# A change to a kernel

A Trainium2 kernel in raw Bass. Each change is traced through the code before it is run; then its result is given, and at the end why.

## The inputs

From the reference program:

~~~python
D_MODEL = 1024
BATCH = 1
SEQ = 512
DEPTH = 2
HEAD_DIM = 64
N_EVEN = (DEPTH + 1) // 2
N_ODD = DEPTH // 2
NORM_EPS = 1e-6
D_FF = ((8 * D_MODEL // 3 + 255) // 256) * 256
POOL_WINDOWS = (2, 4, 8, 16)
POOL_GROUPS = len(POOL_WINDOWS)
POOL_WIDTH = D_MODEL // 4
POOL_GC = POOL_WIDTH // POOL_GROUPS
ATTN_Q_HEADS = (3 * D_MODEL // 4) // HEAD_DIM
ATTN_KV_HEADS = ATTN_Q_HEADS // 3
GQA_GROUP = ATTN_Q_HEADS // ATTN_KV_HEADS
WINDOW = 128
ATTN_BLOCK = 128
ROPE_THETA = 10000.0
EVEN_IN = POOL_WIDTH + (ATTN_Q_HEADS + 2 * ATTN_KV_HEADS) * HEAD_DIM
EVEN_MIX = POOL_WIDTH + ATTN_Q_HEADS * HEAD_DIM
CONV_CH = D_MODEL // 2
CONV_K = 31
SSM_INNER = D_MODEL
SSM_HEAD_DIM = 64
SSM_HEADS = SSM_INNER // SSM_HEAD_DIM
SSM_GROUPS = 4
SSM_STATE = 128
SSM_CONV = 4
SSM_CHUNK = 128
SSM_XBC = SSM_INNER + 2 * SSM_GROUPS * SSM_STATE
ODD_IN = 2 * CONV_CH + SSM_INNER + SSM_XBC + 2 * SSM_HEADS
ODD_MIX = CONV_CH + SSM_INNER
GRID_W = 64
Q_BLOCK = 128
EPS = 1e-6
def setup_inputs(seed=0):
    out = dict(first_inputs(seed))
    for name, value in second_inputs(seed + 1).items():
        if name != "x":
            out[name + "_2"] = value
    return out
def setup_inputs(seed=0):
    import zlib
    import numpy as np
    out = dict(_drawn_inputs(seed))
    spreads = {}
    factors = {'ev_sink': 8.0,
     'cv_ln_b': 4.383,
     'ssm_conv_b': 2.782,
     'q_norm_g_2': 7.412,
     'k_norm_g_2': 7.501,
     'q_a_norm_g_2': 5.779}
    for name, (base, spread) in spreads.items():
        noise = np.random.default_rng([zlib.crc32(name.encode()), seed]).standard_normal(out[name].shape)
        drawn = base * np.exp(spread * noise) if base else spread * noise
        out[name] = jnp.asarray(drawn.astype(out[name].dtype))
    for name, factor in factors.items():
        out[name] = (out[name] * factor).astype(out[name].dtype)
    return out
~~~

## The kernel

This version passes the check below. Parts that the changes do not touch are left out, as marked.

~~~python
from contextlib import ExitStack
import concourse.bass as bass
import numpy as np
from concourse import mybir
P = 128
S = 512
D = 1024
KD = D // P
F = 2816
NF = F // P
EPS = 1e-6
RING = 4
AHEAD = 3
OPEN = 3
DOWN = (8, 8, 6)
ACCS = 4
STAT, SPREAD = 4, 5
SCORES, TURNED, HEADS = 4, 6, 7
F2 = 4096
NH = F2 // 2 // P
HD = 64
# ... lines 22 to 28 left out
CONV_K, CONV_T = 31, 4
SSM_K = 4
SH, SG, SN = 16, 4, 128
ODD_LINS = 2 * CONV_T + 16 + 1 + 8
LOG_TERMS = 7
QR, KR = 3, 2
RAWS = 5
QK = 96
# ... lines 37 to 40 left out
class Counts:
    def __init__(self):
        self.blocks = 0
        self.tiles = 0
        self.hidden = 0
        self.sums = 0
        self.squares = 0
        self.norms = 0
        self.xr = 0
        self.xn = 0
# ... lines 51 to 53 left out
    def at(self, name):
        return self.marks.get(name, 0)
    def copy(self):
        k = Counts()
        k.blocks, k.tiles, k.hidden, k.sums, k.squares = self.blocks, self.tiles, self.hidden, self.sums, self.squares
        k.norms, k.xr, k.xn, k.units, k.heads = self.norms, self.xr, self.xn, self.units, self.heads
        k.marks = dict(self.marks)
        return k
    def add(self, name, n):
        self.marks[name] = self.at(name) + n
class Chain:
    def __init__(self, eng, sem):
        self.eng, self.sem, self.n = eng, sem, 0
    def step(self, ins):
        self.n += 1
        ins.then_inc(self.sem, 1)
        return self.n
    def link(self, ins):
        self.eng.wait_ge(self.sem, self.step(ins))
def build(nc, t, stop=99):
    with ExitStack() as ctx:
        def sb(name, shape, dt=F32):
            return ctx.enter_context(nc.sbuf_tensor(name, shape, dt))
        def sem(name):
            return ctx.enter_context(nc.semaphore(name))
        def over(under, *tensors):
            with ExitStack() as same:
                return [same.enter_context(nc.sbuf_tensor(name, shape, dt)) for name, shape, dt in tensors]
# ... lines 82 to 84 left out
        xh = sb("xh", [P, KD, S], F32R)
        xl = sb("xl", [P, KD, S], F32R)
# ... lines 87 to 89 left out
        ident = sb("ident", [P, P])
        meancol = sb("meancol", [P, 6])
        gains = sb("gains", [P, 20, KD])
        stat = sb("stat", [P, 2, 48])
        red = sb("red", [P, 3, 8])
        sq = sb("sq", [P, 2, S])
        sqsum = sb("sqsum", [P, S])
        tmp = sb("tmp", [P, 2, S])
        work = sb("work", [P, 6, S])
        factor = sqsum[:]
        sig, h = work[:, 0:2, :], work[:, 2:4, :]
        pbuf, ptb, raw = work[:, 0:3, :], work[:, 3:5, :], work[:, 4:6, :]
        o_e = work[:].rearrange("p a b -> p (a b)")[:, 0:1920].rearrange("p (a b) -> p a b", a=3)
        BF16 = mybir.dt.bfloat16
        e_tab, e_wg, e_small, e_nsink, e_pw, e_u, e_a, e_qk, e_v, m_hi, m_lo = over(
            "hh", ("e_tab", [P, 2560], F32), ("e_wg", [P, 2, P], F32), ("e_small", [P, 14], F32),
            ("e_nsink", [P, 12], F32), ("e_pw", [P, 2, S], F32), ("e_u", [P, 2, S + 16], F32),
            ("e_a", [P, 2, S + 16], F32), ("e_qk", [P, 8, S], F32), ("e_v", [P, 2, S], F32),
# ... lines 108 to 120 stand in the diff
        b_tab, b_small, c_hi, c_lo, b_qk, b_va, krot, _, b_q, b_k, b_vb = over(
            "hh", *tab2, *head2, *mid2, ("b_q", [P, 8, S], F32), ("b_k", [P, 8, S], F32), ("b_vb", [P, 4, S], F32))
        (ya_hi, ya_lo, _, yb_hi, yb_lo, mm_hi, mm_lo) = over(
            "hh", *[(n + "_", s, d) for n, s, d in tab2], ("ya_hi", [P, 4, S], F32R), ("ya_lo", [P, 4, S], F32R),
# ... lines 125 to 128 left out
        hh = sb("hh", [P, NF, S], F32R)
        hl = sb("hl", [P, NF, S], F32R)
        bank = [ctx.enter_context(nc.psum_tensor(f"bank{i}", [P, S], F32)) for i in range(8)]
# ... lines 132 to 134 left out
        w_rounded, w_rest = sem("w_rounded"), sem("w_rest")
        blocks_done, acc_drained = sem("blocks_done"), sem("acc_drained")
        silu_done, hh_done, hl_done = sem("silu_done"), sem("hh_done"), sem("hl_done")
        y_squared, sum_used = sem("y_squared"), sem("sum_used")
        dve_step, act_step = sem("dve_step"), sem("act_step")
        x_ready, x_squared = sem("x_ready"), sem("x_squared")
        squares_added = sem("squares_added")
        squares_summed, std_ready = sem("squares_summed"), sem("std_ready")
        h_ready = sem("h_ready")
        rstd_ready, spread_ready = sem("rstd_ready"), sem("spread_ready")
        xn_ready, xh_ready, xl_ready = sem("xn_ready"), sem("xh_ready"), sem("xl_ready")
        stored = sem("stored")
        side_done, raw_copied, rotated = sem("side_done"), sem("raw_copied"), sem("rotated")
        tables_loaded, odd_loaded = sem("tables_loaded"), sem("odd_loaded")
        pooled, pool_rounded, pool_split = sem("pooled"), sem("pool_rounded"), sem("pool_split")
        scores_ready, rowmax_ready, probs_ready = sem("scores_ready"), sem("rowmax_ready"), sem("probs_ready")
# ... lines 151 to 157 stand in the diff
        decays_spread, exps_ready, weighted = sem("decays_spread"), sem("exps_ready"), sem("weighted")
        scanned, pair_read, gated = sem("scanned"), sem("pair_read"), sem("gated")
        up_done, kr_copied, rstd2_ready, cn_ready = sem("up_done"), sem("kr_copied"), sem("rstd2_ready"), sem("cn_ready")
        gate_ready, merged, merged_rounded, merged_split = (sem(n) for n in ("gate_ready", "merged", "merged_rounded", "merged_split"))
# ... lines 162 to 164 left out
        def rest_done(g):
            return RING + g + 1
# ... lines 167 to 170 left out
        def acc_free(n):
            return n + 1
        def drained(n):
            return ACCS + n + 1
# ... lines 175 to 182 left out
        def round_ahead(act, g):
            g += AHEAD
            if g < len(widths):
                round_block(act, g, g % RING, g // RING, widths[g])
        def rest_block(pool, g, slot, width):
            pool.wait_ge(w_rounded, g + 1)
            pool.tensor_tensor(w_lo[:, slot, 0:width], w_raw[:, slot, 0:width],
                               w_hi[:, slot, 0:width].bitcast(F32), ALU.subtract).then_inc(w_rest, 1)
        def products(pe, out, slot, hi, lo, first, last):
            for k in range(len(hi)):
                wh, wl = w_hi[:, slot, k * P:(k + 1) * P], w_lo[:, slot, k * P:(k + 1) * P]
                pe.matmul(out, wh, hi[k], start=first and k == 0, stop=False)
# ... lines 195 to 214 stand in the diff
            dve.wait_ge(spread_ready, c.norms + 1)
        def post_pe(pe, c):
            pe.wait_ge(sum_used, 2 + c.sums)
            sum_squares(pe, sqsum, True)
            spread(pe, c)
# ... lines 220 to 258 left out
        def pre_act(act, c, gain):
# ... lines 260 to 265 left out
            for k in range(KD):
                if c.xr:
                    act.wait_ge(x_ready, c.xr - KD + k + 1)
                act.activation(xh[:, k, :], x[:, k, :], ACT.Copy, scale=gains[:, gain, k:k + 1]).then_inc(xh_ready, 1)
                square(act, c, k, x)
            std(act, c, 1)
        def square(act, c, k, src):
# ... lines 273 to 280 stand in the diff
                pool.tensor_tensor(sqsum[:], sq[:, 0, :] if k == 1 else sqsum[:], sq[:, k % 2, :], ALU.add)\
                    .then_inc(squares_added, 1)
        def pre_pool(pool, c):
            for j in range(RING):
                rest_block(pool, c.blocks + j, (c.blocks + j) % RING, 1024)
            add_squares(pool, c)
        def part(pe, out, slot, k, hi, lo, first, last):
            wh, wl = w_hi[:, slot, k * P:(k + 1) * P], w_lo[:, slot, k * P:(k + 1) * P]
            pe.matmul(out, wh, hi, start=first, stop=False)
            pe.matmul(out, wh, lo, start=False, stop=False)
            return pe.matmul(out, wl, hi, start=False, stop=last)
        def pre_pe(pe, c):
            B, T = c.blocks, c.tiles
# ... lines 294 to 296 left out
            for k in range(KD):
                pe.wait_ge(xl_ready, c.xn + k + 1)
                for j in range(OPEN):
                    mm = part(pe, bank[(T + j) % ACCS][:], (B + j) % RING, k, xh[:, k, :], xl[:, k, :], k == 0, k == KD - 1)
# ... lines 301 to 316 left out
        def norm_pe(pe, c):
            pe.wait_ge(squares_added, c.at("added") + KD - 1)
            sum_squares(pe, sqsum, True)
            spread(pe, c)
        def norm_act(act, c, src, ready):
            for k in range(KD):
                ready(k)
                square(act, c, k, src)
            std(act, c, 1)
            for k in range(KD):
                act.wait_ge(xn_ready, c.at("xnr") + k + 1)
                act.activation(xh[:, k, :], tmp[:, k % 2, :], ACT.Copy).then_inc(xh_ready, 1)
# ... lines 329 to 358 left out
        def ffn_sp(sp, c, i):
            B = c.blocks
# ... lines 361 to 370 left out
        def ffn_pool(pool, c, i):
            B = c.blocks
# ... lines 373 to 379 left out
        def ffn_pe(pe, c, i):
            B, T = c.blocks, c.tiles
# ... lines 382 to 399 left out
        def ffn_act(act, c, i):
            B, T, H = c.blocks, c.tiles, c.hidden
# ... lines 402 to 420 left out
        def ffn_dve(dve, ch, c, i):
            B, T, H = c.blocks, c.tiles, c.hidden
# ... lines 423 to 463 left out
        def xs_of(hi, lo, n, first=0):
            return [hi[:, first + k, :] for k in range(n)], [lo[:, first + k, :] for k in range(n)]
# ... lines 466 to 470 left out
        def project(pe, c, tile, parts):
            pe.wait_ge(acc_drained, acc_free(tile))
            for b, (hi, lo) in enumerate(parts):
                products(pe, bank[tile % ACCS][:], take_block(pe, c), hi, lo, b == 0, b == len(parts) - 1)
        def project_values(pe, c, tile):
            pe.wait_ge(acc_drained, acc_free(tile))
            slot = take_block(pe, c)
            for n in range(4):
                out, tok = bank[tile % ACCS][:, n * P:(n + 1) * P], slice(n * P, (n + 1) * P)
                for k in range(KD):
# ... lines 481 to 483 left out
                    mm = pe.matmul(out, xl[:, k, tok], wh, start=False, stop=k == KD - 1)
            mm.then_inc(blocks_done, 1)
        def scale_values(dve, out, src):
            dve.tensor_tensor(out.rearrange("p (n v) -> p n v", v=P), src.rearrange("p (n v) -> p n v", v=P),
                              stat[:, 1, 0:4].unsqueeze(2).broadcast_to([P, 4, P]), ALU.mult).then_inc(acc_drained, 1)
        def y_begin(dve, ch):
            ch.link(dve.memset(sqsum[:], 0.0))
# ... lines 491 to 500 stand in the diff
            for m in range(KD):
                dve.wait_ge(blocks_done, block_done(g0 + nblk * m + nblk - 1))
                dve.tensor_copy(y[:, m, :], bank[(c.tiles + m) % ACCS][:]).then_inc(acc_drained, 1)
# ... lines 504 to 507 left out
        def attend_pe(pe, c, units):
            n = len(units)
            for s in range(n + 3):
# ... lines 511 to 516 left out
                if 0 <= s - 2 < n:
# ... lines 518 to 521 left out
                    for j in range(len(u["v"])):
                        mm = pe.transpose(bank[TURNED][:, j * P:(j + 1) * P], pbuf[:, g % 3, j * P:(j + 1) * P],
                                          ident[:])
                    mm.then_inc(probs_turned, 1)
                if 0 <= s - 3 < n:
# ... lines 527 to 531 left out
                    for j, v in enumerate(u["v"]):
                        mm = pe.matmul(bank[HEADS][u["half"], u["n"] * P:(u["n"] + 1) * P], v,
# ... lines 534 to 567 left out
                    dve.tensor_tensor(u["lo"], bank[HEADS][u["half"], :], u["hi"].bitcast(F32), ALU.subtract)\
# ... lines 569 to 597 left out
        NB = S // P
# ... lines 599 to 678 left out
        def even_dve(dve, ch, c):
# ... lines 680 to 685 left out
            for n, (kind, i) in enumerate(EVEN_ORDER):
# ... lines 687 to 722 left out
                else:
                    dve.wait_ge(blocks_done, block_done(c.blocks + 10 + i))
                    scale_values(dve, e_v[:, i, :], src)
            dve.wait_ge(acc_drained, drained(c.tiles + len(EVEN_ORDER) - 1))
# ... lines 727 to 729 left out
            k.tiles, k.sums = c.tiles + len(EVEN_ORDER), c.sums
            out_dve(dve, ch, k, 1, c.blocks + 12, y)
# ... lines 732 to 737 stand in the diff
            for m in range(KD):
                for b, nk in enumerate((8, 4)):
                    n = 2 * m + b
                    load(sp, g + n, (g + n) % RING, t["od_out"][m][:, b * 1024:b * 1024 + nk * P])
# ... lines 742 to 761 stand in the diff
            return [(head, st) for head in range(SH) for st in range(4)]
        def odd_pe(pe, c):
            k = c.copy()
            k.blocks += OPEN + 1
            for n in range(OPEN + 1, LAST):
                project(pe, k, c.tiles + n, [xs_of(xh, xl, KD)])
            T = c.tiles + LAST
            pe.wait_ge(acc_drained, acc_free(T))
            pe.wait_ge(steps_ready, 1)
            for n in range(4):
                tok = slice(n * P, (n + 1) * P)
# ... lines 773 to 781 stand in the diff
                n, half = j // 2, j % 2
                for q in range(4):
# ... lines 784 to 802 stand in the diff
                if s == 0 or (s % 16 == 12 and s < 60):
                    grp = 0 if s == 0 else s // 16 + 1
                    if grp < SG:
                        for st in range(4):
                            q = grp * 4 + st
                            if q >= 2:
# ... lines 809 to 814 stand in the diff
                        pe.wait_ge(exps_ready, s - 1)
# ... lines 816 to 822 stand in the diff
                    mm.then_inc(decays_spread, 1)
                if 0 <= s - 2 < n:
# ... lines 825 to 831 left out
                    e = o_e[:, (s - 2) % 3, :]
                    pe.matmul(out[half, st * P:S], o_xf[:, st, cols], e[:, 0:wide], start=st == 0, stop=False,
# ... lines 834 to 846 stand in the diff
            act.dma_start(o_small[:], t["od_small"]).then_inc(odd_loaded, 16)
            act.wait_ge(odd_loaded, 32)
            act.activation(o_a[:, 0:1], o_small[0:32, ALOG:ALOG + 1], ACT.Exp).then_inc(a_ready, 1)
            B, T = c.blocks, c.tiles
            for n in range(LAST):
# ... lines 852 to 858 left out
                elif 2 * CONV_T <= n < 2 * CONV_T + 16:
                    i = n - 2 * CONV_T
                    dst = (o_x[:, i, :] if i < 8 else o_b[:, i - 8, :] if i < 12 else o_c[:, i - 12, :])
                    act.wait_ge(xbc_convolved, i + 1)
                    act.activation(dst, tmp[:, i % 2, :], ACT.Silu).then_inc(xbc_done, 1)
                elif n == 2 * CONV_T + 16:
                    act.wait_ge(dt_arg, 1)
                    act.activation(work[0:32, 3, :], work[0:32, 3, :], ACT.Exp).then_inc(dt_exp, 1)
                elif n > 2 * CONV_T + 16:
# ... lines 868 to 889 stand in the diff
                    act.wait_ge(scanned, s - 2)
                wide = S - st * P
                act.activation(o_e[:, s % 3, 0:wide], bank[4 + 2 * (s % 2)][:, st * P:S], ACT.Exp,
# ... lines 893 to 904 stand in the diff
            ch.link(dve.tensor_copy(o_mask[:, 0, :], o_tab[:, MASK_F:MASK_F + P]))
            ch.link(dve.tensor_copy(o_mask[:, 1, :], o_tab[:, MASK_B:MASK_B + P]))
# ... lines 907 to 928 stand in the diff
                if n < 2 * CONV_T:
                    i = n // 2
                    dst = work[:, i % 2, :] if n % 2 else o_g[:, i, :]
                    dve.tensor_tensor(dst, src[:], factor, ALU.mult).then_inc(acc_drained, 1)
# ... lines 933 to 936 left out
                if n < 2 * CONV_T + 16:
# ... lines 938 to 941 left out
                    def w(j):
                        return o_small[:, SW + i * SSM_K + j:SW + i * SSM_K + j + 1]
                    src = work[:, 2 + i % 2, :]
                    dve.tensor_tensor(src, bank[(T + n) % ACCS][:], factor, ALU.mult).then_inc(acc_drained, 1)
                    tap()
# ... lines 947 to 953 stand in the diff
                        if j < 3:
                            at = ch.step(ins)
# ... lines 956 to 977 stand in the diff
                    ch.link(dve.memset(Dq, 1.0))
                    ch.link(dve.tensor_tensor_scan(C, Dq, Bq, 0.0, ALU.mult, ALU.add))
# ... lines 980 to 990 stand in the diff
            k = c.copy()
            T2, side = T + LAST, c.at("side")
# ... lines 993 to 1000 stand in the diff
                src = bank[(T2 + 1 + j) % ACCS][:].rearrange("p (h d) -> p h d", d=HD)
                dve.wait_ge(side_done, side + 2 + j)
                for d, dst in enumerate((o_xf, o_xb)):
                    step = o_dt[:, n, d * SH + 8 * half:d * SH + 8 * half + 8].unsqueeze(2).broadcast_to([P, 8, HD])
# ... lines 1005 to 1032 stand in the diff
                        for st in range(4):
                            dve.wait_ge(cb_summed, grp * 4 + st + 1)
                            dve.tensor_copy(o_cb[:, grp % 2, st, :], bank[st % 2][:]).then_inc(cb_copied, 1)
# ... lines 1036 to 1045 left out
                if s - 3 >= 0 and (s - 3) % 8 == 7:
                    j = (s - 3) // 8
                    dve.wait_ge(scanned, s - 2)
                    dve.scalar_tensor_tensor(out=o_x[:, j, :], in0=o_x[:, j, :], scalar=o_small[:, DS + j:DS + j + 1],
# ... lines 1050 to 1056 stand in the diff
        COS_A, SIN_A, COS_B, SIN_B, ROT_A, ROT_B = 0, S, 2 * S, 3 * S, 4 * S, 4 * S + P
        NORMS2 = [("qk", i) for i in range(RAWS)] + [("cq", i) for i in range(QR)] + [("kv", i) for i in range(KR)]
        LINS2 = NORMS2 + [("kr", 0), ("va", 0)]
        SIDES2 = ([("spread", i) for i in range(RAWS)] + [("spread", RAWS), ("spread", RAWS + 1), ("rotkr", 0)]
# ... lines 1061 to 1073 left out
        def latent_units():
            return [dict(q=b_q[0:QK, head, n * P:(n + 1) * P], k=b_k[0:QK, head, :], keys=S, mask=None, n=n, half=half,
                         v=[b_vb[:, head // 2, m * P + half.start:m * P + half.stop] for m in range(4)], hi=yb_hi[half, head // 2, :],
                         lo=yb_lo[half, head // 2, :])
# ... lines 1078 to 1117 left out
        def mix2_pe(pe, c):
# ... lines 1119 to 1121 left out
            def sums(i):
                pe.wait_ge(x_squared, c.at("sq") + i + 1)
                col = stat_cols(norm_group(i))
                for n in range(4):
                    src = sq[:, i % 2, n * P:(n + 1) * P]
                    if i < RAWS:
                        mm = pe.matmul(bank[STAT][:, col.start + 2 * n:col.start + 2 * n + 2], src, meancol[:, 4:6],
# ... lines 1129 to 1300 left out
        def mix2_dve(dve, ch, c):
            T, B, L = c.tiles, c.blocks, c.at("tables")
# ... lines 1303 to 1416 left out
        def ffn2_pe(pe, c):
            B, T = c.blocks, c.tiles
# ... lines 1419 to 1436 left out
        def ffn2_act(act, c):
            B, T, H = c.blocks, c.tiles, c.hidden
# ... lines 1439 to 1469 left out
        def ffn2_dve(dve, ch, c):
            B, T, H = c.blocks, c.tiles, c.hidden
# ... lines 1472 to 1498 left out
        for kind, _ in PHASES:
# ... lines 1500 to 1645 left out
def rotation(n, width, first=0):
# ... lines 1647 to 1653 left out
    row, col = np.repeat(np.arange(S // 64), 64).astype(f), np.tile(np.arange(64), S // 64).astype(f)
# ... lines 1655 to 1746 left out
~~~

## The check

Each version is built for the chip and then run in the instruction-level simulator with its race detector on. The run must end, and the outputs must be finite and agree with the reference within bounds. A version can fail by a data race, a semaphore race, a deadlock, NaN or inf, wrong values, a read of memory that it has not written, or a refusal by the build. The simulator fills memory that was never written with NaN and refuses most reads of bytes that still belong to an earlier tile.

## Change 1, to the kernel above

~~~diff
--- before.py
+++ after.py
@@ -108,13 +108,15 @@
             ("m_hi", [P, KD, S], F32R), ("m_lo", [P, KD, S], F32R))
         odd_fixed = [("o_tab", [P, 2 + 2 * P], F32), ("o_small", [P, 234], F32), ("o_a", [32, 2], F32),
                      ("o_r", [32, S], F32), ("o_dt", [P, 4, 32], F32), ("o_nr", [P, 4, 32], F32),
-                     ("o_mask", [P, 2, P], BF16), ("identb", [P, P], BF16), ("o_x", [P, KD, S], F32),
-                     ("o_b", [P, SG, S], F32), ("o_c", [P, SG, S], F32), ("g_hi", [P, CONV_T, S], F32R),
-                     ("g_lo", [P, CONV_T, S], F32R)]
-        o_tab, o_small, o_a, o_r, o_dt, o_nr, o_mask, identb, o_x, o_b, o_c, g_hi, g_lo, o_z, o_g, o_cv = over(
-            "hh", *odd_fixed, ("o_z", [P, KD, S], F32), ("o_g", [P, CONV_T, S], F32), ("o_cv", [P, CONV_T, S], F32))
-        o_y, o_cb = over("hh", *[(n + "_", s, d) for n, s, d in odd_fixed], ("o_y", [P, KD, S], F32),
-                         ("o_cb", [P, 2, 4, S], F32))[-2:]
+                     ("o_mask", [P, 2, P], BF16), ("identb", [P, P], BF16), ("o_r3", [96, S], BF16), ("o_part", [32, S], BF16),
+                     ("o_pick", [96, 32], BF16), ("o_x", [P, KD, S], F32), ("o_b", [P, SG, S], F32),
+                     ("o_c", [P, SG, S], F32)]
+        o_tab, o_small, o_a, o_r, o_dt, o_nr, o_mask, identb, o_r3, o_part, o_pick, o_x, o_b, o_c, g_hi, g_lo, o_z, o_g, o_cv = over(
+            "hh", *odd_fixed, ("g_hi", [P, CONV_T, S], F32R), ("g_lo", [P, CONV_T, S], F32R),
+            ("o_z", [P, KD, S], F32), ("o_g", [P, CONV_T, S], F32), ("o_cv", [P, CONV_T, S], F32))
+        o_cb, o_y = over("hh", *[(n + "_", s, d) for n, s, d in odd_fixed], ("o_cb", [P, 2, 4, S], F32),
+                         ("o_y", [P, KD, S], F32))[-2:]
+        o_sum = work[:, 4, :]
         tab2 = [("b_tab", [P, 4 * S + 2 * P], F32), ("b_small", [P, 24], F32)]
         head2 = [("c_hi", [P, QR + KR, S], F32R), ("c_lo", [P, QR + KR, S], F32R)]
         mid2 = [("b_qk", [P, RAWS, S], F32), ("b_va", [P, S], F32), ("krot", [P, S], F32), ("gap2", [P, S], F32)]
@@ -151,7 +153,7 @@
         probs_scaled, probs_turned, turned_copied = sem("probs_scaled"), sem("probs_turned"), sem("turned_copied")
         attended, head_rounded, head_split = sem("attended"), sem("head_rounded"), sem("head_split")
         a_ready, glu_done, xbc_done, z_done = sem("a_ready"), sem("glu_done"), sem("xbc_done"), sem("z_done")
-        xbc_convolved = sem("xbc_convolved")
+        xbc_convolved, conv_tap, conv_added = sem("xbc_convolved"), sem("conv_tap"), sem("conv_added")
         dt_arg, dt_exp, steps_ready = sem("dt_arg"), sem("dt_exp"), sem("steps_ready")
         centered, normed, g_silu, g_rounded, g_split = (sem(n) for n in ("centered", "normed", "g_silu", "g_rounded", "g_split"))
         scaled_in, cb_summed, cb_copied = sem("scaled_in"), sem("cb_summed"), sem("cb_copied")
@@ -195,20 +197,20 @@
                 pe.matmul(out, wh, lo[k], start=False, stop=False)
                 mm = pe.matmul(out, wl, hi[k], start=False, stop=last and k == len(hi) - 1)
             mm.then_inc(blocks_done, 1)
-        def sum_squares(pe, src, first, mean=0):
+        def sum_squares(pe, src, first, mean=0, to=STAT):
             for n in range(4):
-                mm = pe.matmul(bank[STAT][:, n:n + 1], src[:, n * P:(n + 1) * P], meancol[:, mean:mean + 1],
+                mm = pe.matmul(bank[to][:, n:n + 1], src[:, n * P:(n + 1) * P], meancol[:, mean:mean + 1],
                                start=first and n == 0, stop=True, skip_group_check=True)
             mm.then_inc(squares_summed, 1)
-        def spread(pe, c):
+        def spread(pe, c, to=SPREAD):
             pe.wait_ge(rstd_ready, c.norms + 1)
             for n in range(4):
-                mm = pe.matmul(bank[SPREAD][:, n * P:(n + 1) * P], stat[:, 1, n:n + 1].to_broadcast([P, P]),
+                mm = pe.matmul(bank[to][:, n * P:(n + 1) * P], stat[:, 1, n:n + 1].to_broadcast([P, P]),
                                ident[:], start=True, stop=True)
             mm.then_inc(spread_ready, 1)
-        def std(act, c, n):
+        def std(act, c, n, source=STAT):
             act.wait_ge(squares_summed, c.squares + n)
-            act.activation(stat[:, 0, 0:4], bank[STAT][:, 0:4], ACT.Sqrt, bias=EPS).then_inc(std_ready, 1)
+            act.activation(stat[:, 0, 0:4], bank[source][:, 0:4], ACT.Sqrt, bias=EPS).then_inc(std_ready, 1)
         def rstd(dve, c):
             dve.wait_ge(std_ready, c.at("std") + 1)
             dve.reciprocal(stat[:, 1, 0:4], stat[:, 0, 0:4]).then_inc(rstd_ready, 1)
@@ -273,8 +275,8 @@
             if k >= 2:
                 act.wait_ge(squares_added, c.at("added") + max(1, k - 2))
             act.activation(sq[:, k % 2, :], src[:, k, :], ACT.Square).then_inc(x_squared, 1)
-        def add_squares(pool, c):
-            for k in range(1, KD):
+        def add_squares(pool, c, n=KD):
+            for k in range(1, n):
                 pool.wait_ge(x_squared, c.at("sq") + k + 1)
                 if k >= 2:
                     pool.wait_ge(squares_added, c.at("added") + k - 1)
@@ -491,10 +493,11 @@
         def out_pe(pe, c, parts):
             for m in range(KD):
                 project(pe, c, c.tiles + m, parts)
-        def out_act(act, c, nblk, g0, y):
+        def out_act(act, c, nblk, g0, y, done=0):
             for m in range(KD):
                 for b in range(nblk):
-                    round_ahead(act, g0 + nblk * m + b)
+                    if nblk * m + b >= done:
+                        round_ahead(act, g0 + nblk * m + b)
                 y_act(act, c, m, y)
         def out_dve(dve, ch, c, nblk, g0, y):
             y_begin(dve, ch)
@@ -732,6 +735,7 @@
         SIGN, BACK, MASK_F, MASK_B = 0, 1, 2, 2 + P
         CW, CB_, LG, LB, SW, SB, DS, NG, DTB, ALOG = 0, 124, 128, 132, 136, 200, 216, 224, 232, 233
         LAST = 2 * CONV_T + 25
+        LN_AT = 48
         def odd_sp(sp, c):
             stream_sp(sp, c.blocks, t["od_in"], ODD_LINS)
             g = c.blocks + ODD_LINS
@@ -742,20 +746,44 @@
         def odd_pool(pool, c):
             stream_pool(pool, c.blocks + RING, ODD_LINS - RING)
             g = c.blocks + ODD_LINS
+            pool.wait_ge(steps_ready, 1)
+            for q, j in enumerate(TAPS):
+                for i in (2, 3):
+                    if q:
+                        pool.wait_ge(conv_tap, 2 * q + i - 3)
+                    conv(pool, i, j).then_inc(conv_tap, 1)
+            pool.wait_ge(acc_drained, drained(c.tiles + LAST))
+            for i in range(1, CONV_T):
+                if i == CONV_T - 1 or i == 2:
+                    pool.wait_ge(conv_tap, 2 * CONV_K)
+                    pool.wait_ge(conv_added, i - 1)
+                pool.tensor_tensor(o_sum, o_cv[:, 0, :] if i == 1 else o_sum, o_cv[:, i, :], ALU.add).then_inc(conv_added, 1)
+            add_squares(pool, c, CONV_T)
             k = c.copy()
-            k.add("sq", 4)
+            k.add("sq", CONV_T)
+            k.add("added", CONV_T - 1)
             for n in range(2 * KD):
-                if n == OPEN:
+                if n == RING:
                     add_squares(pool, k)
                 rest_block(pool, g + n, (g + n) % RING, (1024, 512)[n % 2])
+        TAPS = [CONV_K // 2] + [j for j in range(CONV_K) if j != CONV_K // 2]
+        def conv(eng, i, j):
+            d = j - CONV_K // 2
+            w = o_small[:, CW + i * CONV_K + j:CW + i * CONV_K + j + 1]
+            if d == 0:
+                return eng.tensor_scalar(o_cv[:, i, :], o_g[:, i, :], w, o_small[:, CB_ + i:CB_ + i + 1], ALU.mult, ALU.add)
+            a, b = max(0, -d), min(S, S - d)
+            return eng.scalar_tensor_tensor(out=o_cv[:, i, a:b], in0=o_g[:, i, a + d:b + d], scalar=w,
+                                            in1=o_cv[:, i, a:b], op0=ALU.mult, op1=ALU.add)
         def odd_end(c):
             c.blocks += ODD_LINS + 2 * KD
             c.tiles += LAST + 1 + 8
             c.add("side", 1 + 8)
             c.norms += 2
             c.add("std", 1)
-            c.squares += 4 + 4
-            c.add("sq", 4)
+            c.squares += 2
+            c.add("sq", CONV_T)
+            c.add("added", CONV_T - 1)
             norm_end(c)
             out_end(c)
         def ssm_units():
@@ -773,9 +801,6 @@
                 pe.transpose(bank[T % ACCS][:, n * 32:(n + 1) * 32], work[0:32, 2, tok], ident[0:32, 0:32])
                 mm = pe.transpose(bank[T % ACCS][:, P + n * 32:P + (n + 1) * 32], o_r[:, tok], ident[0:32, 0:32])
             mm.then_inc(side_done, 1)
-            pe.wait_ge(acc_drained, drained(T))
-            for i in range(CONV_T):
-                sum_squares(pe, o_cv[:, i, :], i == 0, 1)
             def turn(j):
                 pe.wait_ge(acc_drained, acc_free(T + 1 + j))
                 pe.wait_ge(xbc_done, 16)
@@ -784,19 +809,9 @@
                     mm = pe.transpose(bank[(T + 1 + j) % ACCS][:, q * P:(q + 1) * P],
                                       o_x[:, 4 * half + q, n * P:(n + 1) * P], ident[:])
                 mm.then_inc(side_done, 1)
-            for j in range(4):
+            for j in range(8):
                 turn(j)
-            spread(pe, k)
-            k.norms += 1
-            for j in range(4, 8):
-                turn(j)
-            for i in range(CONV_T):
-                pe.wait_ge(x_squared, c.at("sq") + i + 1)
-                sum_squares(pe, sq[:, i % 2, :], i == 0, 1)
-            spread(pe, k)
-            k.norms += 1
-            pe.wait_ge(scaled_in, 8)
-            pe.wait_ge(g_split, CONV_T)
+            pe.wait_ge(acc_drained, drained(T + 8))
             units = ssm_units()
             n = len(units)
             for s in range(n + 2):
@@ -809,6 +824,19 @@
                                 pe.wait_ge(cb_copied, q - 1)
                             pe.matmul(bank[q % 2][:], o_b[:, grp, st * P:(st + 1) * P], o_c[:, grp, :],
                                       start=True, stop=True).then_inc(cb_summed, 1)
+                if s == LN_AT:
+                    pe.wait_ge(conv_added, CONV_T - 1)
+                    pe.wait_ge(cb_copied, 16)
+                    sum_squares(pe, o_sum, True, 1, 0)
+                elif s == LN_AT + 2:
+                    spread(pe, k, 1)
+                    k.norms += 1
+                elif s == LN_AT + 8:
+                    pe.wait_ge(squares_added, c.at("added") + CONV_T - 1)
+                    sum_squares(pe, sqsum, True, 1, 0)
+                elif s == LN_AT + 11:
+                    spread(pe, k, 1)
+                    k.norms += 1
                 if s < n:
                     head, st = units[s]
                     if s >= 2:
@@ -816,7 +844,7 @@
                     for d, (lo, hi, mask) in enumerate(((st * P, S, o_mask[:, 0, :]), (0, (st + 1) * P, o_mask[:, 1, :]))):
                         row = d * SH + head
                         out = bank[4 + 2 * (s % 2) + d]
-                        pe.matmul(out[:, lo:hi], ident[0:32, row:row + 1].to_broadcast([32, P]), o_r[:, lo:hi],
+                        pe.matmul(out[:, lo:hi], o_pick[:, row:row + 1].to_broadcast([96, P]), o_r3[:, lo:hi],
                                   start=True, stop=True)
                         mm = pe.matmul(out[:, st * P:(st + 1) * P], identb[:], mask, start=False, stop=True,
                                        skip_group_check=True)
@@ -834,13 +862,30 @@
                               skip_group_check=True)
                     pe.matmul(out[half, 0:(st + 1) * P], o_xb[:, st, cols], e[:, wide:640], start=False, stop=st == 3,
                               skip_group_check=True).then_inc(scanned, 1)
-            k.add("sq", 4)
-            norm_pe(pe, k)
-            k.norms += 1
-            pe.wait_ge(xl_ready, c.xn + KD)
-            k.tiles = T + 9
-            out_pe(pe, k, [(xs_of(g_hi, g_lo, 4)[0] + xs_of(xh, xl, 4)[0], xs_of(g_hi, g_lo, 4)[1] + xs_of(xh, xl, 4)[1]),
-                           xs_of(xh, xl, 4, 4)])
+            k.add("added", CONV_T - 1)
+            pe.wait_ge(squares_added, k.at("added") + KD - 1)
+            sum_squares(pe, sqsum, True)
+            B, T = c.blocks + ODD_LINS, T + 9
+            for m in range(2):
+                pe.wait_ge(acc_drained, acc_free(T + m))
+            pe.wait_ge(w_rest, rest_done(B + 3))
+            pe.wait_ge(g_split, CONV_T)
+            for k4 in range(CONV_T):
+                for m in range(2):
+                    part(pe, bank[(T + m) % ACCS][:], (B + 2 * m) % RING, k4, g_hi[:, k4, :], g_lo[:, k4, :], k4 == 0, False)
+            spread(pe, k)
+            for k8 in range(KD):
+                pe.wait_ge(xl_ready, c.xn + k8 + 1)
+                for m in range(2):
+                    b, at = divmod(CONV_T + k8, 8)
+                    mm = part(pe, bank[(T + m) % ACCS][:], (B + 2 * m + b) % RING, at, xh[:, k8, :], xl[:, k8, :],
+                              False, k8 == KD - 1)
+                    if at == 7 or k8 == KD - 1:
+                        mm.then_inc(blocks_done, 1)
+            k.blocks = B + 4
+            (gh, gl), (yh, yl) = xs_of(g_hi, g_lo, CONV_T), xs_of(xh, xl, 4)
+            for m in range(2, KD):
+                project(pe, k, T + m, [(gh + yh, gl + yl), xs_of(xh, xl, 4, 4)])
         def odd_act(act, c):
             act.wait_ge(blocks_done, block_done(c.blocks - 1))
             act.dma_start(o_tab[:], t["tab_odd"]).then_inc(odd_loaded, 16)
@@ -868,22 +913,15 @@
                     i = n - 2 * CONV_T - 17
                     act.wait_ge(acc_drained, drained(T + n))
                     act.activation(o_z[:, i, :], o_z[:, i, :], ACT.Silu).then_inc(z_done, 1)
-            k = c.copy()
-            k.squares += 4
-            for i in range(CONV_T):
-                act.wait_ge(centered, i + 1)
-                if i >= 2:
-                    act.wait_ge(squares_summed, k.squares + i - 1)
-                act.activation(sq[:, i % 2, :], o_cv[:, i, :], ACT.Square).then_inc(x_squared, 1)
-            std(act, k, 4)
-            for i in range(CONV_T):
-                act.wait_ge(normed, i + 1)
-                if i >= 2:
-                    act.wait_ge(g_split, i - 1)
-                act.activation(tmp[:, i % 2, :], o_cv[:, i, :], ACT.Silu, bias=o_small[:, LB + i:LB + i + 1],
-                               scale=o_small[:, LG + i:LG + i + 1]).then_inc(g_silu, 1)
-                act.wait_ge(g_silu, i + 1)
-                act.activation(g_hi[:, i, :], tmp[:, i % 2, :], ACT.Copy).then_inc(g_rounded, 1)
+            k, y_k = c.copy(), c.copy()
+            k.squares += 2
+            y_k.squares += 2
+            y_k.add("sq", CONV_T)
+            y_k.add("added", CONV_T - 1)
+            y_k.add("std", 1)
+            def square_y(j):
+                act.wait_ge(gated, j + 1)
+                square(act, y_k, j, o_x)
             for s, (head, st) in enumerate(ssm_units()):
                 act.wait_ge(decays_spread, s + 1)
                 if s >= 3:
@@ -893,12 +931,31 @@
                                bias=o_nr[:, st, head:head + 1])
                 act.activation(o_e[:, s % 3, wide:640], bank[5 + 2 * (s % 2)][:, 0:(st + 1) * P], ACT.Exp,
                                bias=o_nr[:, st, SH + head:SH + head + 1]).then_inc(exps_ready, 1)
-            k = c.copy()
-            k.squares += 8
-            act.wait_ge(squares_summed, k.squares)
-            norm_act(act, k, o_x, lambda j: act.wait_ge(gated, j + 1))
+                if s == LN_AT + 6:
+                    for i in range(CONV_T):
+                        act.wait_ge(centered, i + 1)
+                        square(act, c, i, o_cv)
+                elif s == LN_AT + 9:
+                    std(act, c, 2, 0)
+                elif s > LN_AT + 9:
+                    square_y(s - LN_AT - 10)
+            for j in range(len(ssm_units()) - LN_AT - 10, KD):
+                square_y(j)
+            round_ahead(act, B + LAST)
+            for i in range(CONV_T):
+                act.wait_ge(normed, i + 1)
+                if i >= 2:
+                    act.wait_ge(g_split, i - 1)
+                act.activation(tmp[:, i % 2, :], o_cv[:, i, :], ACT.Silu, bias=o_small[:, LB + i:LB + i + 1],
+                               scale=o_small[:, LG + i:LG + i + 1]).then_inc(g_silu, 1)
+                act.wait_ge(g_silu, i + 1)
+                act.activation(g_hi[:, i, :], tmp[:, i % 2, :], ACT.Copy).then_inc(g_rounded, 1)
+            std(act, y_k, 1)
+            for j in range(KD):
+                act.wait_ge(xn_ready, c.at("xnr") + j + 1)
+                act.activation(xh[:, j, :], tmp[:, j % 2, :], ACT.Copy).then_inc(xh_ready, 1)
             k.tiles = T + LAST + 9
-            out_act(act, k, 2, B + LAST, o_y)
+            out_act(act, k, 2, B + LAST, o_y, 1)
         def odd_dve(dve, ch, c):
             B, T = c.blocks, c.tiles
             dve.wait_ge(odd_loaded, 32)
@@ -907,22 +964,18 @@
             ch.link(dve.tensor_copy(identb[:], ident[:]))
             dve.wait_ge(a_ready, 1)
             ch.link(dve.tensor_scalar(o_a[:, 1:2], o_a[:, 0:1], -1.0, None, ALU.mult))
-            taps = [(i, j) for p in (0, 2) for j in [15] + [j for j in range(CONV_K) if j != 15] for i in (p, p + 1)]
+            for q in range(3):
+                ch.link(dve.tensor_copy(o_pick[32 * q:32 * (q + 1), :], ident[0:32, 0:32]))
+            taps = [(i, j) for j in TAPS for i in (0, 1)]
             last = {}
             def tap():
                 if not taps:
                     return
                 i, j = taps.pop(0)
-                d = j - CONV_K // 2
-                w = o_small[:, CW + i * CONV_K + j:CW + i * CONV_K + j + 1]
-                if d == 0:
-                    last[i] = ch.step(dve.tensor_scalar(o_cv[:, i, :], o_g[:, i, :], w, o_small[:, CB_ + i:CB_ + i + 1],
-                                                        ALU.mult, ALU.add))
-                    return
-                a, b = max(0, -d), min(S, S - d)
-                dve.wait_ge(dve_step, last[i])
-                last[i] = ch.step(dve.scalar_tensor_tensor(out=o_cv[:, i, a:b], in0=o_g[:, i, a + d:b + d], scalar=w,
-                                                           in1=o_cv[:, i, a:b], op0=ALU.mult, op1=ALU.add))
+                if i in last:
+                    dve.wait_ge(dve_step, last[i])
+                last[i] = ch.step(conv(dve, i, j))
+            A, Bq, C, Dq = (work[0:32, q, :] for q in (2, 3, 4, 5))
             for n in range(LAST):
                 src = bank[(T + n) % ACCS]
                 dve.wait_ge(blocks_done, block_done(B + n))
@@ -947,7 +1000,8 @@
                     dve.wait_ge(acc_drained, drained(T + n))
                     at = ch.step(dve.tensor_scalar(o, src, w(2), o_small[:, SB + i:SB + i + 1], ALU.mult, ALU.add))
                     for j, (a, b, d) in ((0, (2, S, -2)), (1, (1, S, -1)), (3, (0, S - 1, 1))):
-                        tap()
+                        if j == 1:
+                            tap()
                         dve.wait_ge(dve_step, at)
                         ins = dve.scalar_tensor_tensor(out=o[:, a:b], in0=src[:, a + d:b + d], scalar=w(j), in1=o[:, a:b],
                                                        op0=ALU.mult, op1=ALU.add)
@@ -956,22 +1010,29 @@
                         else:
                             ins.then_inc(xbc_convolved, 1)
                 elif n == 2 * CONV_T + 16:
-                    A, Bq, C, Dq = (work[0:32, q, :] for q in (2, 3, 4, 5))
                     dve.wait_ge(xbc_convolved, 16)
                     dve.tensor_tensor(A, src[0:32, :], factor[0:32, :], ALU.mult).then_inc(acc_drained, 1)
                     dve.wait_ge(acc_drained, drained(T + n))
                     ch.link(dve.tensor_scalar(A, A, o_small[0:32, DTB:DTB + 1], None, ALU.add))
                     dve.scalar_tensor_tensor(out=Bq, in0=A, scalar=-1.0, in1=A, op0=ALU.mult, op1=ALU.min)\
                        .then_inc(dt_arg, 1)
+                else:
+                    i = n - 2 * CONV_T - 17
+                    dve.tensor_tensor(o_z[:, i, :], src[:], factor, ALU.mult).then_inc(acc_drained, 1)
+                    for _ in range(0 if 1 <= i <= 3 else 4):
+                        tap()
+                if n == 2 * CONV_T + 18:
                     dve.wait_ge(dt_exp, 1)
                     ch.link(dve.tensor_scalar(C, Bq, 2.0, None, ALU.add))
                     ch.link(dve.reciprocal(C, C))
                     ch.link(dve.tensor_tensor(Bq, Bq, C, ALU.mult))
                     ch.link(dve.tensor_tensor(C, Bq, Bq, ALU.mult))
                     ch.link(dve.tensor_scalar(Dq, C, 1.0 / (2 * LOG_TERMS + 1), None, ALU.mult))
+                elif n == 2 * CONV_T + 19:
                     for q in range(LOG_TERMS - 1, 0, -1):
                         ch.link(dve.scalar_tensor_tensor(out=Dq, in0=Dq, scalar=1.0 / (2 * q + 1), in1=C, op0=ALU.add, op1=ALU.mult))
                     ch.link(dve.scalar_tensor_tensor(out=Dq, in0=Dq, scalar=1.0, in1=Bq, op0=ALU.add, op1=ALU.mult))
+                elif n == 2 * CONV_T + 20:
                     ch.link(dve.tensor_scalar(A, A, 0.0, None, ALU.max))
                     ch.link(dve.scalar_tensor_tensor(out=A, in0=Dq, scalar=2.0, in1=A, op0=ALU.mult, op1=ALU.add))
                     ch.link(dve.tensor_scalar(Bq, A, o_a[:, 1:2], None, ALU.mult))
@@ -980,11 +1041,13 @@
                     ch.link(dve.tensor_scalar(Bq, Bq, o_tab[0:32, BACK:BACK + 1], None, ALU.mult))
                     dve.scalar_tensor_tensor(out=o_r[:], in0=C, scalar=o_tab[0:32, SIGN:SIGN + 1], in1=Bq,
                                              op0=ALU.mult, op1=ALU.add).then_inc(steps_ready, 1)
-                else:
-                    i = n - 2 * CONV_T - 17
-                    dve.tensor_tensor(o_z[:, i, :], src[:], factor, ALU.mult).then_inc(acc_drained, 1)
-                    for _ in range(8):
-                        tap()
+                elif n == 2 * CONV_T + 21:
+                    dve.wait_ge(steps_ready, 1)
+                    ch.link(dve.tensor_copy(o_r3[0:32, :], o_r[:]))
+                    ch.link(dve.tensor_tensor(Bq, o_r[:], o_r3[0:32, :], ALU.subtract))
+                    ch.link(dve.tensor_copy(o_part[:], Bq))
+                    ch.link(dve.tensor_copy(o_r3[32:64, :], o_part[:]))
+                    ch.link(dve.tensor_tensor(o_r3[64:96, :], Bq, o_part[:], ALU.subtract))
             while taps:
                 tap()
             dve.wait_ge(dve_step, ch.n)
@@ -993,8 +1056,6 @@
             dve.wait_ge(side_done, side + 1)
             ch.link(dve.tensor_copy(o_dt[:], bank[T2 % ACCS][:, 0:P]))
             dve.tensor_scalar(o_nr[:], bank[T2 % ACCS][:, P:2 * P], -1.0, None, ALU.mult).then_inc(acc_drained, 1)
-            dve.wait_ge(squares_summed, c.squares + 4)
-            dve.tensor_copy(stat[:, 1, 0:4], bank[STAT][:, 0:4]).then_inc(rstd_ready, 1)
             dve.wait_ge(acc_drained, drained(T2))
             def scale_in(j):
                 n, half = j // 2, j % 2
@@ -1005,28 +1066,27 @@
                     ins = dve.tensor_tensor(dst[:, n, half * S:(half + 1) * S].rearrange("p (h d) -> p h d", d=HD),
                                             src, step, ALU.mult)
                     ins.then_inc(scaled_in if d == 0 else acc_drained, 1)
-            for j in range(4):
+            for j in range(8):
                 scale_in(j)
-            dve.wait_ge(spread_ready, k.norms + 1)
-            k.norms += 1
-            for i in range(CONV_T):
-                dve.tensor_tensor(o_cv[:, i, :], o_cv[:, i, :], bank[SPREAD][:], ALU.subtract).then_inc(centered, 1)
-            for j in range(4, 8):
-                scale_in(j)
-            rstd(dve, k)
-            k.norms += 1
-            k.add("std", 1)
-            dve.wait_ge(centered, CONV_T)
-            for i in range(CONV_T):
-                dve.tensor_tensor(o_cv[:, i, :], o_cv[:, i, :], bank[SPREAD][:], ALU.mult).then_inc(normed, 1)
-            for i in range(CONV_T):
-                dve.wait_ge(g_rounded, i + 1)
-                dve.tensor_tensor(g_lo[:, i, :], tmp[:, i % 2, :], g_hi[:, i, :].bitcast(F32), ALU.subtract)\
-                   .then_inc(g_split, 1)
             dve.wait_ge(z_done, KD)
             units = ssm_units()
             n = len(units)
             for s in range(n + 3):
+                if s == LN_AT + 1:
+                    dve.wait_ge(squares_summed, c.squares + 1)
+                    dve.tensor_copy(stat[:, 1, 0:4], bank[0][:, 0:4]).then_inc(rstd_ready, 1)
+                elif s in (LN_AT + 4, LN_AT + 5):
+                    dve.wait_ge(spread_ready, c.norms + 1)
+                    for i in (0, 1) if s == LN_AT + 4 else (2, 3):
+                        dve.tensor_tensor(o_cv[:, i, :], o_cv[:, i, :], bank[1][:], ALU.subtract).then_inc(centered, 1)
+                elif s == LN_AT + 10:
+                    dve.wait_ge(std_ready, c.at("std") + 1)
+                    dve.reciprocal(stat[:, 1, 0:4], stat[:, 0, 0:4]).then_inc(rstd_ready, 1)
+                elif s in (LN_AT + 12, LN_AT + 13):
+                    dve.wait_ge(spread_ready, c.norms + 2)
+                    dve.wait_ge(centered, CONV_T)
+                    for i in (0, 1) if s == LN_AT + 12 else (2, 3):
+                        dve.tensor_tensor(o_cv[:, i, :], o_cv[:, i, :], bank[1][:], ALU.mult).then_inc(normed, 1)
                 if s == 0 or (s % 16 == 12 and s < 60):
                     grp = 0 if s == 0 else s // 16 + 1
                     if grp < SG:
@@ -1050,7 +1110,14 @@
                                              in1=bank[2 + j % 2][:], op0=ALU.mult, op1=ALU.add).then_inc(pair_read, 1)
                     dve.wait_ge(pair_read, j + 1)
                     dve.tensor_tensor(o_x[:, j, :], o_x[:, j, :], o_z[:, j, :], ALU.mult).then_inc(gated, 1)
+            for i in range(CONV_T):
+                dve.wait_ge(g_rounded, i + 1)
+                dve.tensor_tensor(g_lo[:, i, :], tmp[:, i % 2, :], g_hi[:, i, :].bitcast(F32), ALU.subtract)\
+                   .then_inc(g_split, 1)
+            dve.wait_ge(g_split, CONV_T)
             dve.wait_ge(gated, KD)
+            k.norms += 2
+            k.add("std", 1)
             norm_dve(dve, k, o_x, lambda j: o_small[:, NG + j:NG + j + 1])
             k.tiles = T2 + 9
             out_dve(dve, ch, k, 2, B + LAST, o_y)
~~~

### Trace

1. Hunks in order.
 - Layout: `o_r3`, `o_part`, `o_pick` join `odd_fixed`; `g_hi`, `g_lo` leave it; `o_cb` now precedes `o_y`; `o_sum` is `work[:, 4, :]`.
 - Semaphores: `conv_tap`, `conv_added` are new.
 - `sum_squares`, `spread`, `std` take a bank argument; `add_squares` takes a count; `out_act` takes `done`.
 - `odd_pool`: Pool convolves channels 2 and 3, sums `o_cv` into `o_sum`, adds four squares; the second `add_squares` moves from `n == OPEN` to `n == RING`.
 - `odd_end`: `squares` grows by 2, `added` by 3.
 - `odd_pe`: the layer-norm sums enter the scan at `LN_AT` = 48 on banks 0 and 1; decays use `o_pick`/`o_r3`; the first two output tiles are opened by hand.
 - `odd_act`: squares of `o_cv` and `o_x` move into the scan; one `round_ahead` is placed after them.
 - `odd_dve`: tap order, split log steps, the three-part `o_r3`, and norm work inside the scan.

2. Layout. The first overlay after `odd_fixed` is `g_hi` 8 KiB, `g_lo` 8 KiB, `o_z` 16 KiB. The second is `o_cb` 2·4·512·4 = 16 KiB, then `o_y` 16 KiB. So `o_cb` lies on `g_hi`/`g_lo`. Does ACT write `g_hi` while `o_cb` is still read? The write follows `square_y(7)`, which waits `gated` 8. DVE gives that after `scanned` 64, and PE's last scan product consumes the last weighted unit. The order is sound if that point is reached.

3. New operands. `o_pick` gets three copies of `ident[0:32, 0:32]` at partitions 0, 32 and 64. `o_r3` is written in three parts, each by `ch.link`, before DVE's later `acc_drained` increments. PE waits `drained(T + 8)`. The matmul has K = 96 on both sides, both BF16. In `tensor_tensor(o_r3[64:96, :], Bq, o_part[:], ...)` both inputs start at partition 0, so the quadrant rule for two SBUF inputs in the Trainium skill's VectorE page is kept. These operands look legal.

4. Removed `pe.wait_ge(scaled_in, 8)`. For each j, DVE writes `o_xf` first and `o_xb` second, and only the second gives `acc_drained`. PE waits for the eighth. The Trainium skill's PSUM page calls the VectorE queue strict FIFO, and a scan product also comes after the later weighted operation on DVE. No stale read is established.

5. Pool convolution. It starts after `steps_ready` 1. For q = 1, i = 2 it waits `conv_tap` 1; for i = 3 it waits 2; for q = 30, i = 3 it waits 60. Each wait covers the previous tap of that channel. The sums: i = 1 reads DVE's channels 0 and 1 after `drained(c.tiles + LAST)`; i = 2 waits 62 taps and `conv_added` 1; i = 3 waits `conv_added` 2. `o_sum` begins at flat element 2048 of `work`, past the 1920 of `o_e`. Nothing overlaps there. How `o_g` itself becomes ready is in left-out lines.

6. Norm inside the scan.
 - PE s = 48 waits `conv_added` 3 and `cb_copied` 16 (group 3 is copied at DVE s = 44), then writes bank 0.
 - DVE s = 49 copies it to `stat`; PE s = 50 spreads to bank 1; DVE s = 52 and 53 subtract.
 - ACT s = 54 squares four channels.
 - Pool adds three times; PE s = 56 waits `added + 3`.
 - ACT s = 57 takes the root with `squares + 2`; DVE s = 58 inverts it; PE s = 59 spreads; DVE s = 60 and 61 multiply.

 Can PE's wait at 56 block ACT 54? ACT 54 needs `decays_spread` 55, from PE 54, and `scanned` 52, from PE 53. DVE 53 needs only units already exponentiated and PE's spread at s = 50. The chain runs forward.

7. Buffer reuse between the two square passes. ACT's first `square_y` is at s = 58, after `std` has waited for the PE sum that followed three Pool adds. So `sq` and `sqsum` are free. `square_y(0)` at s = 58 and `square_y(1)` at s = 59 need `gated` 1 and 2, given at DVE s = 10 and 18.

8. `square_y(2)` at ACT s = 60. `square` holds `if k >= 2: act.wait_ge(squares_added, c.at("added") + max(1, k - 2))`. With `y_k.add("added", CONV_T - 1)` the target is base + 3 + 1 = base + 4. The layer-norm adds supply base + 3. The fourth increment is the k = 1 add of the second `add_squares(pool, k)`. Where is Pool then?

9. Pool after the first `add_squares` runs `for n in range(2 * KD)`: n = 0, 1, 2, 3 are `rest_block(pool, g + n, ...)`, and only at `n == RING`, n = 4, does it run `add_squares(pool, k)`. `rest_block` at n = 3 begins with `pool.wait_ge(w_rounded, g + 4)`. The old threshold `OPEN` = 3 placed the adds after n = 2, needing only `w_rounded` g + 3. So the question is who rounds block g + 3, and when.

10. `round_ahead` adds `AHEAD` = 3 to its argument. Block g + 3 comes from `round_ahead(act, B + LAST)`. `LAST` = 8 + 25 = 33 and `ODD_LINS` = 8 + 16 + 1 + 8 = 33, so B + LAST = g. In the new ACT code that call stands after the unit loop and after `for j in range(len(ssm_units()) - LN_AT - 10, KD): square_y(j)`, that is, after all eight squares.

11. Could an earlier ACT line round g + 3? The rounding lines of ACT's projection loop are left out, but the change does not touch them. The old `out_act(act, k, 2, B + LAST, o_y)` called `round_ahead(g0)` for m = 0, b = 0, which rounded g + 3 at that later place. The new `done=1` skips exactly that call, because the explicit one replaces it. A second rounding of g + 3 in the loop would have counted `w_rounded` one too far in the passing version. Hence `w_rounded` stands at g + 3 while ACT is in the scan.

12. The cycle follows. ACT at s = 60 waits `squares_added` base + 4, which only Pool gives. Pool at n = 3 waits `w_rounded` g + 4, which only ACT gives, later in its own in-order stream. `square_y(0)` and `square_y(1)` have no such wait, so ACT does reach s = 60. PE then starves on `exps_ready` for unit 61, and so does DVE. No schedule avoids this.

13. Remaining places. The output tiles use `w_rest` through B + 3, which is why Pool was to prepare four blocks before the squares. `g_split` is waited before those tiles read `g_hi`/`g_lo`. Bank use (T, T + 1 modulo 4) waits on `acc_free`. These places lie behind the blockage and show no other certain fault.

14. Weighing. Steps 2 to 7 show no certain race, bad operand or unwritten read before the block. Steps 8 to 12 show a wait cycle between ACT and Pool on every schedule. The one reservation is the left-out rounding line in ACT's loop, which the `done=1` accounting settles. The forecast is a deadlock in the odd block's scan.

Verdict before the run: it deadlocks (chance of passing: 4 in 100).

### Result

The version was refused by the build.

~~~text
ValueError: I-2139: Engine Pool is invalid for TensorScalarPtr instruction. Must be DVE. A scalar_tensor_tensor runs only on the Vector engine (DVE), and the compiler refuses the program. Use nc.vector.scalar_tensor_tensor
  line 1598, in build: @block.gpsimd
  line 1614, in _: odd_pool(pool, c)
  line 754, in odd_pool: conv(pool, i, j).then_inc(conv_tap, 1)
  line 776, in conv: return eng.scalar_tensor_tensor(out=o_cv[:, i, a:b], in0=o_g[:, i, a + d:b + d], scalar=w,
~~~

## Trying a fix

The build refuses `scalar_tensor_tensor` on Pool. `conv(pool, i, j)` takes its `d == 0` branch at the first entry of `TAPS`, which was accepted as `tensor_scalar`; the next tap reaches the refused line. A repair can keep channels 2 and 3 on Pool: scale into `tmp` with `tensor_scalar`, then add with `tensor_tensor`, a semaphore wait between. `tmp` is idle after `xbc_done` 16.
Two hidden faults are mended as well. Steps 8 to 12 found the `n == RING` cycle. Also, the hand-opened tiles signal `blocks_done` for B, B + 2, B + 1, B + 3, so count 2, which likely releases the copy of tile T and slot B + 1, arrives at `k8` = 3, before either tile ends. The increments must follow block order, each after its block's last product.

~~~diff
--- before.py
+++ after.py
@@ -155,4 +155,5 @@
         a_ready, glu_done, xbc_done, z_done = sem("a_ready"), sem("glu_done"), sem("xbc_done"), sem("z_done")
         xbc_convolved, conv_tap, conv_added = sem("xbc_convolved"), sem("conv_tap"), sem("conv_added")
+        conv_scaled = sem("conv_scaled")
         dt_arg, dt_exp, steps_ready = sem("dt_arg"), sem("dt_exp"), sem("steps_ready")
         centered, normed, g_silu, g_rounded, g_split = (sem(n) for n in ("centered", "normed", "g_silu", "g_rounded", "g_split"))
@@ -748,9 +749,17 @@
             g = c.blocks + ODD_LINS
             pool.wait_ge(steps_ready, 1)
+            pool.wait_ge(xbc_done, 16)
             for q, j in enumerate(TAPS):
                 for i in (2, 3):
-                    if q:
-                        pool.wait_ge(conv_tap, 2 * q + i - 3)
-                    conv(pool, i, j).then_inc(conv_tap, 1)
+                    if q == 0:
+                        conv(pool, i, j).then_inc(conv_tap, 1)
+                        continue
+                    d = j - CONV_K // 2
+                    a, b = max(0, -d), min(S, S - d)
+                    w = o_small[:, CW + i * CONV_K + j:CW + i * CONV_K + j + 1]
+                    pool.wait_ge(conv_tap, 2 * q + i - 3)
+                    pool.tensor_scalar(tmp[:, i % 2, a:b], o_g[:, i, a + d:b + d], w, None, ALU.mult).then_inc(conv_scaled, 1)
+                    pool.wait_ge(conv_scaled, 2 * q + i - 3)
+                    pool.tensor_tensor(o_cv[:, i, a:b], o_cv[:, i, a:b], tmp[:, i % 2, a:b], ALU.add).then_inc(conv_tap, 1)
             pool.wait_ge(acc_drained, drained(c.tiles + LAST))
             for i in range(1, CONV_T):
@@ -764,5 +773,5 @@
             k.add("added", CONV_T - 1)
             for n in range(2 * KD):
-                if n == RING:
+                if n == OPEN:
                     add_squares(pool, k)
                 rest_block(pool, g + n, (g + n) % RING, (1024, 512)[n % 2])
@@ -875,12 +884,13 @@
                     part(pe, bank[(T + m) % ACCS][:], (B + 2 * m) % RING, k4, g_hi[:, k4, :], g_lo[:, k4, :], k4 == 0, False)
             spread(pe, k)
-            for k8 in range(KD):
+            order = [(k8, m) for k8 in range(KD - 2) for m in range(2)]
+            order += [(k8, m) for m in range(2) for k8 in (KD - 2, KD - 1)]
+            for k8, m in order:
                 pe.wait_ge(xl_ready, c.xn + k8 + 1)
-                for m in range(2):
-                    b, at = divmod(CONV_T + k8, 8)
-                    mm = part(pe, bank[(T + m) % ACCS][:], (B + 2 * m + b) % RING, at, xh[:, k8, :], xl[:, k8, :],
-                              False, k8 == KD - 1)
-                    if at == 7 or k8 == KD - 1:
-                        mm.then_inc(blocks_done, 1)
+                b, at = divmod(CONV_T + k8, 8)
+                mm = part(pe, bank[(T + m) % ACCS][:], (B + 2 * m + b) % RING, at, xh[:, k8, :], xl[:, k8, :],
+                          False, k8 == KD - 1)
+                if k8 == KD - 1 or k8 == (3, KD - 2)[m]:
+                    mm.then_inc(blocks_done, 1)
             k.blocks = B + 4
             (gh, gl), (yh, yl) = xs_of(g_hi, g_lo, CONV_T), xs_of(xh, xl, 4)
~~~

Pool then builds only `tensor_scalar` and `tensor_tensor`; both waits of tap q on channel i use `2 * q + i - 3`, and no SBUF is added, only one semaphore. With `OPEN`, the second squares need no block that ACT rounds later. `blocks_done` now rises in block order, with counts 2 and 4 at the ends of the tiles. What remains is a left-out use of `tmp`, Pool's later build checks and the dropped `scaled_in` wait. A pass is more likely than not. Chance of passing: 66 in 100.

The patched version passed the check.

The patched version passed in the simulator and was not run on a chip, so the split taps build and no hang, race or wrong value remains there. The patch cures the refusal and keeps channels 2 and 3 on Pool, at the price of two Pool instructions per later tap. The `OPEN` and `blocks_done` hunks were not tested alone. The first undoes the move to `RING`; calling `round_ahead(act, B + LAST)` before `square_y(2)` would also take that wait out of the printed cycle. That `tmp` is idle was inferred partly across left-out lines.

## Why change 1 failed

The rule comes from the message: only the Vector engine runs this operation. Before the change every tap was issued on `dve`, the centre tap as `tensor_scalar` and the others as `scalar_tensor_tensor`, and that engine choice protected them.

A second rule concerns `blocks_done`. A count names no block, so the n-th increment must come only after the products of the first n blocks, as the waits number them. The body of `block_done` is left out; it is taken here as the count through the named block. `out_dve` waits `block_done(g0 + nblk * m + nblk - 1)`. Two increments at `k8` = 3 let that wait pass for tile 0 while PE still has products to add to its bank.

On a chip. The build refuses this version, so no program exists and nothing reaches a chip.

The trace in hindsight. Step 5 missed the fault. Its `conv_tap` values hold, but it never asked which instruction Pool issues. Step 3 checked only the new matmul and `o_r3` operands, and its close, "These operands look legal", did not reach `return eng.scalar_tensor_tensor(out=o_cv[:, i, a:b], ...`, the changed line that matters. The printed code shows that `eng` receives `pool`; the rule itself has to be known.

Steps 8 to 12 name a second fault, which could only show after a successful build. The failing version never ran, and the patched version took the cycle out together with the refusal, so no run shows the hang; the printed waits support it. The verdict named the hang because step 5 had missed the refusal, which comes first.

Step 13 is false where it finds "no other certain fault". In the hand-opened tiles the second increment is tile 1's first block, not tile 0's second, so DVE may copy tile 0's bank before its sum is complete. No run tested that fault alone either.

To carry over. When a change passes an engine as a parameter to a helper that used to be written for one engine, list each instruction the helper can return on each branch and check it against the engines that may run it. `scalar_tensor_tensor` is refused on Pool.
